# First trip of the FFN up-projection: weight loading in 128-column blocks and a chunk-major loop order

A Trainium2 kernel in Tile, reviewed for correctness before it was run.

## The reference

~~~python
import math
import jax, jax.numpy as jnp
from jax import lax
import numpy as np
D_MODEL = 1024
BATCH = 1
SEQ = 1024
DEPTH = 1
DEC_BATCH = 8
DEC_SEQ = 8
PAST_LEN = 2048
PAGE_SIZE = 128
HEAD_DIM = 64
HEADS_PER_GROUP = 4
ATTN_GROUPS = ((128, 1), (512, 4), (2048, 16))
N_HEADS = HEADS_PER_GROUP * len(ATTN_GROUPS)
ATTN_WIDTH = N_HEADS * HEAD_DIM
ATTN_OUT_WIDTH = HEADS_PER_GROUP * HEAD_DIM
N_BUCKETS = 32
MAX_DISTANCE = 2048
QUERY_BLOCK = 128
POOL_WINDOWS = (2, 4, 8, 16)
POOL_WIDTH = D_MODEL // 2
POOL_GROUP_WIDTH = POOL_WIDTH // len(POOL_WINDOWS)
POOL_STATE = max(POOL_WINDOWS) - 1
D_FF = ((8 * D_MODEL // 3 + 127) // 128) * 128
EPS = 1e-6
IN_WIDTH = 3 * ATTN_WIDTH + POOL_WIDTH + 2 * D_MODEL
IN_SPLITS = (ATTN_WIDTH, 2 * ATTN_WIDTH, 3 * ATTN_WIDTH,
             3 * ATTN_WIDTH + POOL_WIDTH, 3 * ATTN_WIDTH + POOL_WIDTH + D_MODEL)
kernel_name = "hybrid_dilated_attn_pool_macaron_step"
def _rmsnorm(x, g):
    xf = x.astype(jnp.float32)
    y = xf * lax.rsqrt(jnp.mean(xf * xf, axis=-1, keepdims=True) + EPS)
    return (y * g.astype(jnp.float32)).astype(x.dtype)
def _head_rmsnorm(x, g):
    xf = x.astype(jnp.float32)
    y = xf * lax.rsqrt(jnp.mean(xf * xf, axis=-1, keepdims=True) + EPS)
    return (y * g.astype(jnp.float32)[None, None]).astype(x.dtype)
def _swiglu(x, w_up, w_down):
    gate, up = jnp.split(x @ w_up, 2, axis=-1)
    return (jax.nn.silu(gate) * up) @ w_down
def _t5_buckets(distance):
    max_exact = N_BUCKETS // 2
    d = np.asarray(distance, dtype=np.int32)
    ratio = np.log(np.maximum(d, 1).astype(np.float32) / np.float32(max_exact))
    large = max_exact + (ratio / np.float32(math.log(MAX_DISTANCE / max_exact))
                         * (N_BUCKETS - max_exact)).astype(np.int32)
    large = np.minimum(large, N_BUCKETS - 1)
    return np.where(d < max_exact, d, large).astype(np.int32)
def _dilated_attention(q, k, v, past_kv, rel_bias_table):
    B, T = q.shape[:2]
    qb = math.gcd(T, QUERY_BLOCK)
    n_blocks = T // qb
    scale = HEAD_DIM ** -0.5
    neg = jnp.finfo(jnp.float32).min
    kv_new = jnp.stack([k, v], axis=2)
    kv_alls, offsets, biases, new_state = [], [], [], []
    for g, (win, dil) in enumerate(ATTN_GROUPS):
        kv_g = kv_new[:, :, :, g * HEADS_PER_GROUP:(g + 1) * HEADS_PER_GROUP]
        if past_kv is None:
            kv_all = kv_g
            keep = min(win, T)
        else:
            kv_all = jnp.concatenate([past_kv[g].astype(kv_g.dtype), kv_g], axis=1)
            keep = past_kv[g].shape[1]
        new_state.append(kv_all[:, kv_all.shape[1] - keep:])
        kv_alls.append(kv_all)
        offsets.append(kv_all.shape[1] - T)
        dist = dil * np.arange(win // dil + 1)
        biases.append(rel_bias_table[_t5_buckets(dist)][:, g * HEADS_PER_GROUP:(g + 1) * HEADS_PER_GROUP]
                      .astype(jnp.float32))
    def block(i):
        start = i * qb
        q_blk = lax.dynamic_slice_in_dim(q, start, qb, axis=1)
        outs, lses = [], []
        for g, (win, dil) in enumerate(ATTN_GROUPS):
            n_keys = win // dil + 1
            idx = offsets[g] + start + jnp.arange(qb)[:, None] - dil * jnp.arange(n_keys)[None, :]
            valid = idx >= 0
            kv_blk = jnp.take(kv_alls[g], jnp.maximum(idx, 0), axis=1)
            qg = q_blk[:, :, g * HEADS_PER_GROUP:(g + 1) * HEADS_PER_GROUP].astype(jnp.float32)
            logits = jnp.einsum('bqhd,bqjhd->bqjh', qg, kv_blk[:, :, :, 0].astype(jnp.float32)) * scale
            logits = jnp.where(valid[None, :, :, None], logits + biases[g][None, None], neg)
            m = jnp.max(logits, axis=2, keepdims=True)
            p = jnp.exp(logits - m)
            denom = jnp.sum(p, axis=2)
            o = jnp.einsum('bqjh,bqjhd->bqhd', p, kv_blk[:, :, :, 1].astype(jnp.float32)) / denom[..., None]
            outs.append(o)
            lses.append(m[:, :, 0] + jnp.log(denom))
        wts = jax.nn.softmax(jnp.stack(lses, axis=0), axis=0)
        o = jnp.sum(wts[..., None] * jnp.stack(outs, axis=0), axis=0)
        return o.astype(q.dtype)
    o = lax.map(block, jnp.arange(n_blocks))
    o = o.transpose(1, 0, 2, 3, 4).reshape(B, T, ATTN_OUT_WIDTH)
    return o, new_state
def _multiscale_pool(u, past, pos0, w_group, scale):
    B, T, C = u.shape
    ue = jnp.concatenate([past.astype(u.dtype), u], axis=1)
    cs = jnp.cumsum(ue.astype(jnp.float32), axis=1)
    cs = jnp.concatenate([jnp.zeros((B, 1, C), jnp.float32), cs], axis=1)
    pos = pos0 + jnp.arange(T)
    outs = []
    for gi, win in enumerate(POOL_WINDOWS):
        sl = slice(gi * POOL_GROUP_WIDTH, (gi + 1) * POOL_GROUP_WIDTH)
        s = cs[:, POOL_STATE + 1:, sl] - cs[:, POOL_STATE + 1 - win:POOL_STATE + 1 - win + T, sl]
        cnt = jnp.minimum(pos + 1, win).astype(jnp.float32)[None, :, None]
        outs.append(s / cnt - u[:, :, sl].astype(jnp.float32))
    d = jnp.stack(outs, axis=2)
    y = jnp.einsum('btgc,gcd->btgd', d, w_group.astype(jnp.float32)).reshape(B, T, C)
    y = y * scale.astype(jnp.float32)
    return y.astype(u.dtype), ue[:, ue.shape[1] - POOL_STATE:]
def _layer(x, pos0, past_kv, past_pool, w, rel_bias_table):
    B, T, _ = x.shape
    x = x + 0.5 * _swiglu(_rmsnorm(x, w["norm_ffn1"]), w["ffn1_w_up"], w["ffn1_w_down"])
    h = _rmsnorm(x, w["norm_mix"])
    q, k, v, u, g_a, g_b = jnp.split(h @ w["w_in"], IN_SPLITS, axis=-1)
    q = _head_rmsnorm(q.reshape(B, T, N_HEADS, HEAD_DIM), w["q_norm"])
    k = _head_rmsnorm(k.reshape(B, T, N_HEADS, HEAD_DIM), w["k_norm"])
    v = v.reshape(B, T, N_HEADS, HEAD_DIM)
    attn, new_kv = _dilated_attention(q, k, v, past_kv, rel_bias_table)
    pooled, new_pool = _multiscale_pool(u, past_pool, pos0, w["pool_w_group"], w["pool_scale"])
    merged = (jax.nn.sigmoid(g_a) * (attn @ w["w_attn_branch"])
              + jax.nn.sigmoid(g_b) * (pooled @ w["w_pool_branch"]))
    x = x + merged @ w["w_out"]
    x = x + 0.5 * _swiglu(_rmsnorm(x, w["norm_ffn2"]), w["ffn2_w_up"], w["ffn2_w_down"])
    return x, new_kv, new_pool
def setup_inputs(seed: int = 0) -> dict:
    key = jax.random.key(seed)
    ks = jax.random.split(key, 24)
    f32 = jnp.float32
    def nrm(k, shape, s=1.0):
        return jax.random.normal(k, shape, f32) * s
    def gain(k, shape):
        return 1.0 + 0.05 * jax.random.normal(k, shape, f32)
    win_len = [min(win, PAST_LEN) for win, _ in ATTN_GROUPS]
    return {
        "x_prompt": nrm(ks[0], (BATCH, SEQ, D_MODEL)),
        "x_sample": nrm(ks[1], (DEC_BATCH, DEC_SEQ, D_MODEL)),
        "cache_kv_w128": nrm(ks[2], (DEPTH, DEC_BATCH, win_len[0], 2, HEADS_PER_GROUP, HEAD_DIM)),
        "cache_kv_w512": nrm(ks[3], (DEPTH, DEC_BATCH, win_len[1], 2, HEADS_PER_GROUP, HEAD_DIM)),
        "cache_kv_w2048": nrm(ks[4], (DEPTH, DEC_BATCH, win_len[2], 2, HEADS_PER_GROUP, HEAD_DIM)),
        "state_pool": nrm(ks[5], (DEPTH, DEC_BATCH, POOL_STATE, POOL_WIDTH)),
        "rel_bias_table": nrm(ks[6], (N_BUCKETS, N_HEADS), 0.5),
        "norm_ffn1": gain(ks[7], (DEPTH, D_MODEL)),
        "ffn1_w_up": nrm(ks[8], (DEPTH, D_MODEL, 2 * D_FF), D_MODEL ** -0.5),
        "ffn1_w_down": nrm(ks[9], (DEPTH, D_FF, D_MODEL), D_FF ** -0.5),
        "norm_mix": gain(ks[10], (DEPTH, D_MODEL)),
        "w_in": nrm(ks[11], (DEPTH, D_MODEL, IN_WIDTH), D_MODEL ** -0.5),
        "q_norm": gain(ks[12], (DEPTH, N_HEADS, HEAD_DIM)),
        "k_norm": gain(ks[13], (DEPTH, N_HEADS, HEAD_DIM)),
        "pool_w_group": nrm(ks[14], (DEPTH, len(POOL_WINDOWS), POOL_GROUP_WIDTH, POOL_GROUP_WIDTH),
                            POOL_GROUP_WIDTH ** -0.5),
        "pool_scale": gain(ks[15], (DEPTH, POOL_WIDTH)),
        "w_attn_branch": nrm(ks[16], (DEPTH, ATTN_OUT_WIDTH, D_MODEL), ATTN_OUT_WIDTH ** -0.5),
        "w_pool_branch": nrm(ks[17], (DEPTH, POOL_WIDTH, D_MODEL), POOL_WIDTH ** -0.5),
        "w_out": nrm(ks[18], (DEPTH, D_MODEL, D_MODEL), D_MODEL ** -0.5),
        "norm_ffn2": gain(ks[19], (DEPTH, D_MODEL)),
        "ffn2_w_up": nrm(ks[20], (DEPTH, D_MODEL, 2 * D_FF), D_MODEL ** -0.5),
        "ffn2_w_down": nrm(ks[21], (DEPTH, D_FF, D_MODEL), D_FF ** -0.5),
    }
def reference(x_prompt, x_sample, cache_kv_w128, cache_kv_w512, cache_kv_w2048, state_pool,
              rel_bias_table, norm_ffn1, ffn1_w_up, ffn1_w_down, norm_mix, w_in, q_norm, k_norm,
              pool_w_group, pool_scale, w_attn_branch, w_pool_branch, w_out,
              norm_ffn2, ffn2_w_up, ffn2_w_down):
    xp, xs = x_prompt, x_sample
    kv_p, kv_s = ([], [], []), ([], [], [])
    pool_p, pool_s = [], []
    for layer in range(DEPTH):
        w = dict(norm_ffn1=norm_ffn1[layer], ffn1_w_up=ffn1_w_up[layer], ffn1_w_down=ffn1_w_down[layer],
                 norm_mix=norm_mix[layer], w_in=w_in[layer], q_norm=q_norm[layer], k_norm=k_norm[layer],
                 pool_w_group=pool_w_group[layer], pool_scale=pool_scale[layer],
                 w_attn_branch=w_attn_branch[layer], w_pool_branch=w_pool_branch[layer],
                 w_out=w_out[layer], norm_ffn2=norm_ffn2[layer], ffn2_w_up=ffn2_w_up[layer],
                 ffn2_w_down=ffn2_w_down[layer])
        zero_pool = jnp.zeros((xp.shape[0], POOL_STATE, POOL_WIDTH), xp.dtype)
        xp, nkv_p, npool_p = _layer(xp, 0, None, zero_pool, w, rel_bias_table)
        past = (cache_kv_w128[layer], cache_kv_w512[layer], cache_kv_w2048[layer])
        xs, nkv_s, npool_s = _layer(xs, PAST_LEN, past, state_pool[layer], w, rel_bias_table)
        for g in range(len(ATTN_GROUPS)):
            kv_p[g].append(nkv_p[g])
            kv_s[g].append(nkv_s[g])
        pool_p.append(npool_p)
        pool_s.append(npool_s)
    kv128_prompt = jnp.stack(kv_p[0], axis=0)
    kv512_prompt = jnp.stack(kv_p[1], axis=0)
    kv2048_prompt = jnp.stack(kv_p[2], axis=0)
    kv128_sample = jnp.stack(kv_s[0], axis=0)
    kv512_sample = jnp.stack(kv_s[1], axis=0)
    kv2048_sample = jnp.stack(kv_s[2], axis=0)
    pool_prompt = jnp.stack(pool_p, axis=0)
    pool_sample = jnp.stack(pool_s, axis=0)
    return (xp, xs, kv128_prompt, kv512_prompt, kv2048_prompt, pool_prompt,
            kv128_sample, kv512_sample, kv2048_sample, pool_sample)
_drawn_inputs = setup_inputs
def setup_inputs(seed=0):
    import zlib
    import numpy as np
    out = dict(_drawn_inputs(seed))
    spreads = {}
    factors = {'q_norm': 8.0, 'pool_scale': 2.679, 'norm_ffn2': 3.138}
    for name, (base, spread) in spreads.items():
        noise = np.random.default_rng([zlib.crc32(name.encode()), seed]).standard_normal(out[name].shape)
        drawn = base * np.exp(spread * noise) if base else spread * noise
        out[name] = __import__('jax').numpy.asarray(drawn.astype(out[name].dtype))
    for name, factor in factors.items():
        out[name] = (out[name] * factor).astype(out[name].dtype)
    return out
~~~

## The kernel before

This version passed the check below.

Parts that the change does not touch are left out, as marked.

~~~python
import heapq
import math
from contextlib import ExitStack
import numpy as np
import concourse.bass as bass
import concourse.tile as tile
from concourse import mybir
from concourse.masks import make_identity
from concourse._compat import with_exitstack
F32 = mybir.dt.float32
F32R = mybir.dt.float32r
I32 = mybir.dt.int32
AF = mybir.ActivationFunctionType
ALU = mybir.AluOpType
AX = mybir.AxisListType
PSUM = bass.MemoryType.PSUM
DRAM = bass.MemoryType.DRAM
P = 128
D = 1024
KD = D // P
TP = 1024
B = 8
Q = 8
NS = B * Q
T = TP + NS
DFF = 2816
CH = ((0, 360), (360, 360), (720, 368))
AW = 768
OFF_U = 3 * AW
OFF_GA = OFF_U + 512
OFF_GB = OFF_GA + D
EPS = 1e-6
NEG = -1e30
WIN = (128, 512, 2048)
DIL = (1, 4, 16)
KEEP = (128, 512, 1024)
NCLS = (1, 4, 8)
BL = 448
UW = 264
SPACE = 2.7
FD = (4, 3, 3, 2)
CDELAY = 12
VAHEAD, VSPACE = 5, 1.0
def _bias_onehots():
    oh = np.zeros((33, 4 * BL), np.float32)
    def bucket(d):
        ratio = np.log(np.maximum(d, 1).astype(np.float32) / np.float32(16))
        large = 16 + (ratio / np.float32(math.log(2048 / 16)) * 16).astype(np.int32)
        return np.where(d < 16, d, np.minimum(large, 31))
    for a in range(4):
        g = min(a, 2)
        bk = bucket(DIL[g] * np.arange(129, dtype=np.int32))
        for i in range(BL):
# ... lines 54 to 60 left out
            oh[bk[j] if 0 <= j <= 128 else 32, a * BL + i] = 1.0
    return oh
class Interleaver:
    def __init__(self):
        self.clock, self.heap, self.n, self.due = 0.0, [], 0, 0.0
    def spawn(self, gen, delay=0.0):
# ... lines 67 to 70 left out
        else:
            self._step(job)
        return job
    def _push(self, job, dt):
        self.n += 1
# ... lines 76 to 90 left out
    def finish(self, job):
        self.due = self.clock
        while job is not None and not job[1]:
            self._step(job)
@with_exitstack
def body(ctx, tc, x_prompt, x_sample, c128, c512, c2048, state_pool, rel_bias_table,
# ... lines 97 to 100 left out
    V, S, G, PE = nc.vector, nc.scalar, nc.gpsimd, nc.tensor
# ... lines 102 to 107 left out
    const = ctx.enter_context(tc.tile_pool(name="const", bufs=1))
    hp = ctx.enter_context(tc.tile_pool(name="hp", bufs=1))
    wp = ctx.enter_context(tc.tile_pool(name="wp", bufs=3))
    il = Interleaver()
    norms = [None, None, None]
    tmp_pool = [None]
    ps = ctx.enter_context(tc.tile_pool(name="ps", bufs=4, space=PSUM))
    dr = ctx.enter_context(tc.tile_pool(name="dr", bufs=1, space=DRAM))
    def psa():
        return ps.tile([P, 512], F32, tag="a", name="psa")
    def psb():
        return ps.tile([P, 512], F32, tag="b", name="psb")
    def tmp():
        return tmp_pool[0].tile([P, 368], F32, tag="tmp", name="tmp", bufs=8)
    ident = const.tile([P, P], F32, name="ident")
    make_identity(nc, ident)
    halves = const.tile([P, 2], F32, name="halves")
# ... lines 125 to 127 left out
    ones = const.tile([P, P], F32, name="ones")
    V.memset(ones, 1.0)
    gains = const.tile([P, 3, KD], F32, name="gains")
    for i, gn in enumerate((norm_ffn1, norm_mix, norm_ffn2)):
        G.dma_start(out=gains[:, i, :], in_=gn[0].rearrange("(k p) -> p k", p=P))
    psc = const.tile([P, 4], F32, name="psc")
    G.dma_start(out=psc, in_=pool_scale[0].rearrange("(k p) -> p k", p=P))
    gq = const.tile([P, 2, 2, 3], F32, name="gq")
    hm = const.tile([P, 4], F32, name="hm")
    G.dma_start(out=hm, in_=hmask)
    neg = const.tile([NS, NS], F32, name="neg")
    V.memset(neg, NEG)
    h_hi = hp.tile([P, KD, T], F32R, name="h_hi")
    h_lo = hp.tile([P, KD, T], F32R, name="h_lo")
    x_scr = dr.tile([P, KD, T], F32, name="x_scr")
    y_scr = dr.tile([4, P, T], F32, name="y_scr")
    t_scr = dr.tile([2 * KD, P, T], F32, name="t_scr")
    u_scr = dr.tile([TP, 3, UW], F32, name="u_scr")
    q_scr = dr.tile([3, NS, 256], F32, name="q_scr")
    kv_scr = dr.tile([2, 3, NS, 256], F32, name="kv_scr")
    p_scr = dr.tile([NS, 512], F32, name="p_scr")
    o_scr = dr.tile([B * 4 * Q, 64], F32, name="o_scr")
    a_scr = dr.tile([P, 2, T], F32, name="a_scr")
    b_scr = dr.tile([3, NS, 4, 192], F32, name="b_scr")
    f_scr = dr.tile([4, 4, BL], F32, name="f_scr")
    f_rep = dr.tile([4, 4, P, BL], F32, name="f_rep")
    last_load = [None]
    def load(out, in_):
        last_load[0] = nc.sync.dma_start(out=out, in_=in_)
    def pinned_dma(out, in_):
        tc.keep_in_program_order(G.dma_start(out=out, in_=in_))
    copies = []
    for g, w in enumerate(WIN):
        n = (w - 8) * 512
        for b in range(B):
# ... lines 163 to 165 left out
            for i in range(np_):
                ap = [[m // 16, 16], [1, m // 16]]
                o = b * w * 512 + i * m
                copies.append((bass.AP(tensor=dst.tensor, offset=dst.offset + o, ap=ap),
                               bass.AP(tensor=src.tensor, offset=src.offset + o + 8 * 512, ap=ap)))
    copies = copies[::-1]
    def some_copies(n):
        for _ in range(min(n, len(copies))):
            o, i = copies.pop()
            with tc.issue_after(last_load[0].ins):
                nc.sync.dma_start(out=o, in_=i)
    def split(hi, lo, src):
        S.activation(hi, src, AF.Copy)
        V.tensor_tensor(out=lo, in0=src, in1=hi.bitcast(F32), op=ALU.subtract)
    def wtiles():
        return [[wp.tile([P, KD, P], F32R, tag=x, name=x) for x in ("wh", "wl")] for _ in range(2)]
    def wsplit(w, f, sl, raw):
        split(w[f][0][:, sl, :], w[f][1][:, sl, :], raw[:, :, f * P:(f + 1) * P])
    def wunit(src):
        w = wtiles()
        raws = []
        for k0 in range(0, KD, 4):
            raw = wp.tile([P, 4, 256], F32, tag="wr", name="wr", bufs=3)
            load(raw, src[k0 * P:(k0 + 4) * P].rearrange("(k p) n -> p k n", p=P))
            raws.append((raw, slice(k0, k0 + 4)))
        for f in range(2):
            for raw, sl in raws:
                wsplit(w, f, sl, raw)
        return w
    fetched = []
    def fetch(*srcs):
        w = wtiles()
        def steps():
            raws, k = [], 0
            for src in srcs:
                for r in range(0, src.shape[0], 512):
                    m = min(src.shape[0] - r, 512) // P
                    raw = wp.tile([P, 4, 256], F32, tag="wr", name="wr", bufs=3)[:, :m]
                    load(raw, src[r:r + m * P].rearrange("(k p) n -> p k n", p=P))
                    raws.append((raw, slice(k, k + m)))
                    k += m
            for f in range(2):
                for i, (raw, sl) in enumerate(raws):
                    yield FD[2 * f + i]
                    wsplit(w, f, sl, raw)
        fetched.append((w, il.spawn(steps())))
    def taken():
        w, job = fetched.pop(0)
        il.finish(job)
        return w
    def mm3(out, pairs, us=0.0):
        n = len(pairs)
        for i, (lh, ll, rh, rl) in enumerate(pairs):
            if i and us:
# ... lines 220 to 222 left out
            PE.matmul(out, ll, rh, start=False, stop=i == n - 1)
    def proj(w, half, c, hi, lo, ks=(0, KD)):
        if hi is h_hi:
            il.finish(norms[c])
        c0, n = CH[c]
        o = psa()[:, :n]
        wh, wl = w[half]
        mm3(o, [(wh[:, k, :], wl[:, k, :], hi[:, k, c0:c0 + n], lo[:, k, c0:c0 + n])
                for k in range(*ks)], 0.462)
        clock_after[0] += 0.462
        return o
    clock_after = [0.0]
    def go():
        us, clock_after[0] = clock_after[0], 0.0
        il.advance(us)
    def rsqrt(v, y, t):
        V.tensor_scalar(out=t.bitcast(I32), in0=v.bitcast(I32), scalar1=1, scalar2=None,
                        op0=ALU.logical_shift_right)
        V.tensor_scalar(out=y.bitcast(I32), in0=t.bitcast(I32), scalar1=-1, scalar2=0x5f3759df,
# ... lines 242 to 246 left out
    def norm(xt, c, gi):
        c0, n = CH[c]
        accs = []
        for eng, ks in ((V, (0, 1, 2, 3, 4)), (G, (5, 6, 7))):
            acc = tmp()[:, :n]
            S.activation(acc, xt[:, ks[0], c0:c0 + n], AF.Square)
            for k in ks[1:]:
                sq = tmp()[:, :n]
                S.activation(sq, xt[:, k, c0:c0 + n], AF.Square)
                eng.tensor_tensor(out=acc, in0=acc, in1=sq, op=ALU.add)
            accs.append(acc)
        V.tensor_tensor(out=accs[0], in0=accs[0], in1=accs[1], op=ALU.add)
        yield 5.5
# ... lines 260 to 264 left out
        st = tmp_pool[0].tile([P, 3, 3], F32, tag="nst", name="nst", bufs=2)
# ... lines 266 to 269 left out
        for i, (a, m) in enumerate(pieces):
            V.tensor_scalar(out=dg[:, a:a + m], in0=ident[:, P - m:], scalar1=st[:, 1, i:i + 1],
                            scalar2=None, op0=ALU.mult)
        yield 5
        normed(xt, c, gi, dg)
    def normed(xt, c, gi, dg):
        c0, n = CH[c]
        r = psb()[:, :n]
        PE.matmul(r, ones, dg, start=True, stop=True)
        for k in range(KD):
            h = tmp()[:, :n]
            V.scalar_tensor_tensor(out=h, in0=xt[:, k, c0:c0 + n], scalar=gains[:, gi, k:k + 1],
                                   in1=r, op0=ALU.mult, op1=ALU.mult)
            hi = h_hi[:, k, c0:c0 + n]
            S.activation(hi, h, AF.Copy)
            (G if k % 3 == 1 else V).tensor_tensor(out=h_lo[:, k, c0:c0 + n], in0=h,
                                                   in1=hi.bitcast(F32), op=ALU.subtract)
    def ffn(xt, w_up, w_down, ncopy, hook):
        fctx = ExitStack()
        fp = fctx.enter_context(tc.tile_pool(name="fp", bufs=1, side="right"))
        def down(j, hh, hl, last):
            raws, pcs = [], {}
            for f in range(2):
                r = fp.tile([P, D], F32, tag="dr", name="dr", bufs=2)
                load(r, w_down[(2 * j + f) * P:(2 * j + f + 1) * P, :])
                raws.append(r)
            some_copies(ncopy)
            for dq in range(4):
                for f in range(2):
                    ph = fp.tile([P, 256], F32R, tag="dh", name="dh", bufs=8)
                    pl = fp.tile([P, 256], F32R, tag="dl", name="dl", bufs=8)
                    split(ph, pl, raws[f][:, dq * 256:(dq + 1) * 256])
                    pcs[dq, f] = (ph, pl)
            def one(d, c):
                c0, n = CH[c]
                o = psb()[:, :n]
                sl = slice((d % 2) * P, (d % 2 + 1) * P)
                mm3(o, [(pcs[d // 2, f][0][:, sl], pcs[d // 2, f][1][:, sl],
                         hh[:, f, c0:c0 + n], hl[:, f, c0:c0 + n]) for f in range(2)])
                xd = xt[:, d, c0:c0 + n]
                V.scalar_tensor_tensor(out=xd, in0=o, scalar=0.5, in1=xd, op0=ALU.mult, op1=ALU.add)
                il.advance(0.92)
            if last:
                for c in range(3):
                    for d in range(KD):
                        one(d, c)
                        hook(c, d)
            else:
                for d in range(KD):
                    for c in range(3):
                        one(d, c)
        def gate(w, f, c):
            o = proj(w, f, c, h_hi, h_lo)
            t = tmp()[:, :CH[c][1]]
            S.activation(t, o, AF.Silu)
            go()
            return t
        def up(w, f, c, t, hh, hl):
            c0, n = CH[c]
            o = proj(w, f, c, h_hi, h_lo)
            V.tensor_tensor(out=t, in0=t, in1=o, op=ALU.mult)
            split(hh[:, f, c0:c0 + n], hl[:, f, c0:c0 + n], t)
            go()
        prev = None
        for j in range(11):
            wg = wunit(w_up[:, j * 256:(j + 1) * 256])
            sil = {}
            if prev is not None:
                for f in range(2):
                    for c in range(3):
                        sil[f, c] = gate(wg, f, c)
                down(*prev, False)
            wu = wunit(w_up[:, DFF + j * 256:DFF + (j + 1) * 256])
            hh = fp.tile([P, 2, T], F32R, tag="hh", name="hh")
            hl = fp.tile([P, 2, T], F32R, tag="hl", name="hl")
            if prev is None:
                for f in range(2):
                    for c in range(3):
                        up(wu, f, c, gate(wg, f, c), hh, hl)
            else:
                for f in range(2):
                    for c in range(3):
                        up(wu, f, c, sil[f, c], hh, hl)
            prev = (j, hh, hl)
        down(*prev, True)
        fctx.close()
    ntile = 9
    xctx = ExitStack()
    xpool = xctx.enter_context(tc.tile_pool(name="xpool", bufs=1))
    xt = xpool.tile([P, KD, T], F32, name="xt")
    tmp_pool[0] = xctx.enter_context(tc.tile_pool(name="tp", bufs=1))
    bctx = ExitStack()
    bp = bctx.enter_context(tc.tile_pool(name="bp", bufs=1, side="right"))
    tb = bp.tile([33, 12], F32, name="tb")
    oh = bp.tile([33, 4 * BL], F32, name="oh")
    def biases():
        V.memset(tb[32:33, :], NEG)
        G.dma_start(out=tb[0:32, :], in_=rel_bias_table)
        G.dma_start(out=oh, in_=onehots)
        for g in range(4):
            o = psb()[0:4, :BL]
            hs = 4 * min(g, 2)
            PE.matmul(o, tb[:, hs:hs + 4], oh[:, g * BL:(g + 1) * BL], start=True, stop=True)
            fr = bp.tile([4, BL], F32, tag="fr", name="fr", bufs=3)
            V.tensor_copy(fr, o)
            G.dma_start(out=f_scr[g], in_=fr)
            if g != 2:
                G.dma_start(out=f_rep[g], in_=fr.unsqueeze(1).to_broadcast([4, P, BL]))
    ictx = ExitStack()
    ip = ictx.enter_context(tc.tile_pool(name="ip", bufs=1, side="right"))
    st = ip.tile([P, 3, ntile], F32, name="ist")
    V.memset(st, 1.0)
    xns = []
    for t in range(ntile):
        rows = P if t < 8 else NS
        xn = ip.tile([P, D], F32, tag="xn", name="xn", bufs=7)
        load(xn[:rows], xp[t * P:(t + 1) * P, :] if t < 8 else xs)
        xns.append(xn)
    for c, (c0, n) in enumerate(CH):
        tiles = range(3 * c, 3 * c + 3)
        for t in tiles:
            rows = P if t < 8 else NS
            sq = ip.tile([P, D], F32, tag="sq", name="sq", bufs=1)
            S.activation(sq[:rows], xns[t][:rows], AF.Square, accum_out=st[:rows, 0, t:t + 1])
            for hf in range(2):
                o = psb()
                for k in range(4):
                    kk = hf * 4 + k
                    PE.transpose(out=o[:, k * rows:(k + 1) * rows],
                                 in_=xns[t][:rows, kk * P:(kk + 1) * P],
                                 identity=ident[:rows, :rows])
                o = o[:, :4 * rows].rearrange("p (k r) -> p k r", k=4)
                dst = xt[:, hf * 4:hf * 4 + 4, t * P:t * P + rows]
# ... lines 403 to 410 left out
        dg = ip.tile([P, 368], F32, tag="dg", name="dg", bufs=2)[:, :n]
        t0 = c0
        while t0 < c0 + n:
            t, a = t0 // P, t0 % P
            m = min(P - a, c0 + n - t0)
            V.tensor_scalar(out=dg[:, t0 - c0:t0 - c0 + m], in0=ident[:, a:a + m],
                            scalar1=st[:, 1, t:t + 1], scalar2=None, op0=ALU.mult)
            t0 += m
        normed(xt, c, 0, dg)
# ... lines 420 to 423 left out
    def fbias(g, off, ap):
        return bass.AP(tensor=f_scr.tensor, offset=f_scr.offset + g * 4 * BL + off, ap=ap)
    for g in range(3):
        G.dma_start(out=b_scr[g][:, :, P:], in_=neg.unsqueeze(1).to_broadcast([NS, 4, NS]))
# ... lines 428 to 439 left out
    def hook1(c, d):
        if d < KD - 1:
            return
        spill(c)
        norms[c] = il.spawn(norm(xt, c, 1))
    ffn(xt, ffn1_w_up[0], ffn1_w_down[0], 2, hook1)
    qctx = ExitStack()
    qp = qctx.enter_context(tc.tile_pool(name="qp", bufs=2, side="right"))
    def xq():
        return qp.tile([P, 512], F32, tag="xq", name="xq", bufs=3)
    pctx = ExitStack()
    pp = pctx.enter_context(tc.tile_pool(name="pp", bufs=1, side="right"))
    ups = [pp.tile([P, 16 + TP], F32, name=f"up{i}") for i in range(4)]
    uss = [pp.tile([P, B, 23], F32, name=f"us{i}") for i in range(4)]
    pa = [pp.tile([P, 16 + TP], F32, name=f"pa{i}") for i in range(2)]
    pas = [pp.tile([P, B, 23], F32, name=f"pas{i}") for i in range(2)]
    wgr = pp.tile([P, 4, P], F32, name="wgr")
    rc = pp.tile([P, 15], F32, name="rc")
# ... lines 458 to 464 left out
    pinned_dma(out=pool_s[0][:, 0:7, :], in_=state_pool[0][:, 8:15, :])
    wus = [wunit(wi[:, OFF_U:OFF_U + 256])]
    for c, gi in [(c, gi) for i in range(2) for c in range(3) for gi in (2 * i, 2 * i + 1)]:
            c0, n = CH[c]
            if (c, gi) == (0, 1):
                wus.append(wunit(wi[:, OFF_U + 256:OFF_U + 512]))
            o = proj(wus[gi // 2], gi % 2, c, h_hi, h_lo)
            np_ = min(n, TP - c0)
# ... lines 473 to 479 left out
    sp = sctx.enter_context(tc.tile_pool(name="sp", bufs=1))
    s_new = sp.tile([NS, 3, 4, NS], F32, name="s_new")
    sc = [sp.tile([P, NS * 4], F32, name=f"sc{g}") for g in range(3)]
    def pooling():
# ... lines 484 to 491 left out
        for gi in range(4):
            PE.transpose(out=op[:15, gi * P:(gi + 1) * P], in_=ups[gi][:, 16 + TP - 15:16 + TP],
                         identity=ident)
            uc = pp.tile([P, NS], F32, tag="uc", name="uc", bufs=2)
# ... lines 496 to 505 left out
        for gi in range(4):
# ... lines 507 to 518 left out
            d = pp.tile([P, T], F32, tag="d", name="d")
# ... lines 520 to 528 left out
            for c0, n in CH:
                o = psb()[:, :n]
                PE.matmul(o, wgr[:, gi, :], d[:, c0:c0 + n], start=True, stop=True)
                y = pp.tile([P, 368], F32, tag="y", name="y", bufs=2)[:, :n]
# ... lines 533 to 552 left out
    def token_rows(dst, g, t):
        if g == 0:
            return dst[t * P:(t + 1) * P]
        if g == 1:
            r = t // 2 + 512 * (t % 2)
            return dst[r:r + 509:4]
        return dst[t:t + 1017:8]
    def store_kv(g, t, kind, tl):
        if t == 8:
            G.dma_start(out=kv_scr[kind, g], in_=tl[:NS, :])
            G.dma_start(out=kvs[g][:, WIN[g] - Q:WIN[g], kind * 256:(kind + 1) * 256],
                        in_=kv_scr[kind, g].rearrange("(b q) d -> b q d", q=Q))
            return
        if g == 0 and t < 7 or g == 1 and t % 2 == 0:
            return
        dst = kvp[g][:, kind, :]
        if g == 0:
# ... lines 570 to 574 left out
    def qkv(g, gp, follow):
        qT = gp.tile([P, 2, TP], F32, name="qT")
        kT = gp.tile([P, 2, TP], F32, name="kT")
        vs = gp.tile([P, 8, 256], F32, name="vs")
        rq = gp.tile([P, 36], F32, name="rq")
        qs = qp.tile([P, 2, NS], F32, tag="qs", name="qs", bufs=1)
        ks = qp.tile([P, 2, NS], F32, tag="ks", name="ks", bufs=1)
        jobs = []
        for kind in range(3):
# ... lines 584 to 586 left out
            for f in range(2):
                if kind:
                    raws.append(rp.tile([P, T], F32, tag="raw", name="raw"))
                if kind < 2:
                    sqs.append(rp.tile([P, T], F32, tag="raw", name="sqs"))
# ... lines 592 to 603 left out
            if kind == 0:
                jobs.append(il.spawn(queries(g, sqs, rq, qs), 2))
            elif kind == 1:
                jobs.append(il.spawn(keys(g, raws, sqs, kT, ks), 2))
            else:
                jobs.append(il.spawn(values_of(g, raws, vs), 2))
        def tail():
            for job in jobs:
                il.finish(job)
            for i in range(2):
# ... lines 614 to 618 left out
                V.tensor_tensor(out=s_new[:, g, i::2, :], in0=o.rearrange("p (h k) -> p h k", h=2),
                                in1=rq[:NS, 32 + i:36:2].unsqueeze(2).to_broadcast([NS, 2, NS]),
                                op=ALU.mult)
            return
            yield
        return qT, kT, vs, rq, il.spawn(tail(), 13)
    def token_major(raw, tiles):
        o = psb()
        rows = P if len(tiles) == 2 else NS
        for i, t in enumerate(tiles):
            for a in range(2):
                PE.transpose(out=o[:rows, i * 256 + a * P:i * 256 + (a + 1) * P],
                             in_=raw[a][:, t * P:t * P + rows], identity=ident)
        il.clock += 0.22 * len(tiles)
        return o[:rows, :len(tiles) * 256]
    TILES = [(0, 1), (2, 3), (4, 5), (6, 7), (8,)]
    def head_norms(sqs, y):
# ... lines 636 to 642 left out
        st = qp.tile([P, 2, 36], F32, tag="st", name="st", bufs=2)
# ... lines 644 to 649 left out
    def by_head(y, tiles, rows):
        c = slice(4 * tiles[0], 4 * tiles[-1] + 4)
        return y[:rows, c].unsqueeze(2).to_broadcast([rows, 4 * len(tiles), 64])
    def queries(g, sqs, rq, qs):
        head_norms(sqs, rq)
# ... lines 655 to 664 left out
    def keys(g, raws, sqs, kT, ks):
        rk = qp.tile([P, 36], F32, tag="rk", name="rk", bufs=1)
# ... lines 667 to 669 left out
        def back(tiles, xn):
            nt, rows = len(tiles), xn.shape[0]
            tr = psb()
            for i in range(nt):
# ... lines 674 to 680 left out
        for tiles in TILES:
# ... lines 682 to 687 left out
            for i, t in enumerate(tiles):
                store_kv(g, t, 0, xn[:, i * 256:(i + 1) * 256])
            pending.append((tiles, xn))
            yield 1.8
            if len(pending) > 1:
                back(*pending.pop(0))
        yield 1.2
# ... lines 695 to 708 left out
    def attention(g, qkvs):
# ... lines 710 to 712 left out
        bias = ap.tile([P, 4, nb], F32, tag="bias", name="bias", bufs=1)
# ... lines 714 to 716 left out
        def scores(t):
            if g == 0 and t > 0 or g == 1 and t % 2:
                kt = (t - 1, t)
            else:
                kt = (t,)
            nk = len(kt) * P
            k0 = kt[0] * P
            s = ap.tile([P, 4, nk], F32, tag="s", name="s")
            us = ap.tile([P, UW], F32, tag="us", name="us")
            os_ = [psb()[:, :2 * nk] for _ in range(2)]
            for a in range(2):
                for i in range(2):
                    r = slice(64 * i, 64 * i + 64)
                    PE.matmul(os_[i][:, a * nk:(a + 1) * nk], qT[r, a, t * P:(t + 1) * P],
                              kT[r, a, k0:k0 + nk], start=True, stop=True)
            for i, o in enumerate(os_):
                for a in range(2):
# ... lines 734 to 738 left out
            V.tensor_reduce(out=nm, in_=s, axis=AX.X, op=ALU.max)
            V.tensor_scalar(out=nm, in0=nm, scalar1=-1.0, scalar2=None, op0=ALU.mult)
            for h in range(4):
                S.activation(s[:, h, :], s[:, h, :], AF.Exp, bias=us[:, 256 + h:257 + h],
                             accum_out=us[:, 260 + h:261 + h])
            return kt, s, us
        def weights(kt, s, us):
            pts = []
            for i in range(len(kt)):
# ... lines 748 to 751 left out
                pt = ap.tile([P, 512], F32, tag="pt", name="pt")
                if i == 0:
                    S.activation(pt, o, AF.Copy)
                else:
                    V.tensor_copy(pt, o)
                pts.append(pt)
            return pts
        def values(t, kt, us, pts):
            o = psb()[:, :256]
            for h in range(4):
                for i, k in enumerate(kt):
                    PE.matmul(o[:, h * 64:(h + 1) * 64], pts[i][:, h * P:(h + 1) * P],
                              vs[:, k, h * 64:(h + 1) * 64], start=i == 0, stop=i == len(kt) - 1)
            S.activation(us[:, :256], o, AF.Copy)
            G.dma_start(out=token_rows(u_scr[:, g, :], g, t), in_=us)
        prev = None
        for t in range(9):
            cur = scores(t) if t < 8 else None
            if t < 8:
                il.clock += 0.0017 * 1000 * len(cur[0]) / 2
            yield 2.0
            if prev is not None:
                pts = weights(*prev)
                il.clock += 0.5 * len(prev[0])
                yield 1.5
                values(t - 1, prev[0], prev[2], pts)
                il.clock += 0.45 * len(prev[0])
            prev = cur
    q_ready = [False] * 3
    def sample_scores():
# ... lines 782 to 789 left out
        for g in (2, 1, 0):
            while not q_ready[g]:
                yield 3
            for b in range(B):
                kt = None
                for q0 in range(0, Q, 2):
                    nr = min(NCLS[g], 2)
                    r0 = q0 % NCLS[g] if g else 0
                    if g or kt is None:
                        kt = s1.tile([P, nr, 256], F32, tag="kt", name="kt", bufs=4)
                        load(kt, cview(g, b, r0, nr, 0))
                    qb = s1.tile([P, 2, 256], F32, tag="qb", name="qb", bufs=4)
                    t0 = b * Q + q0
                    load(qb, bass.AP(tensor=q_scr.tensor,
                                     offset=q_scr.offset + (g * NS + t0) * 256,
                                     ap=[[0, P], [256, 2], [1, 256]]))
                    loaded.append((g, t0, kt, qb))
                    if len(loaded) > 3:
                        multiply(*loaded.pop(0))
                    yield -SPACE
        for step in loaded:
            multiply(*step)
    def cview(g, b, r, nr, kind):
        off = (b * WIN[g] + r) * 512 + kind * 256
        return bass.AP(tensor=caches[g].tensor, offset=caches[g].offset + off,
                       ap=[[DIL[g] * 512, P], [512, nr], [1, 256]])
    def combine(cp):
        for t in range(8):
            o = cp.tile([P, 256], F32, tag="co", name="co")
            rt = cp.tile([P, 3, UW], F32, tag="rt", name="rt")
            load(rt, u_scr[t * P:(t + 1) * P])
            st = cp.tile([P, 32], F32, tag="cst", name="cst")
            nm, e, den = st[:, 0:4], st[:, 4:16].rearrange("p (g h) -> p g h", g=3), st[:, 16:20]
# ... lines 823 to 840 left out
            if t:
                combined(cp, t - 1, prev)
            prev = o
            yield 3
        yield 3
        combined(cp, 7, prev)
    def combined(cp, t, o):
        tr = psb()[:, :256]
        for i in range(2):
            PE.transpose(out=tr[:, i * P:(i + 1) * P], in_=o[:, i * P:(i + 1) * P], identity=ident)
        av = cp.tile([P, 2, P], F32, tag="av", name="av")
        S.activation(av, tr.rearrange("p (a x) -> p a x", a=2), AF.Copy)
        G.dma_start(out=a_scr[:, :, t * P:(t + 1) * P], in_=av)
    def sample():
        sm = ExitStack()
        pt_p = sm.enter_context(tc.tile_pool(name="pt_p", bufs=1))
        pz = [pt_p.tile([P, B, NCLS[g], Q, 4], F32, name=f"pz{g}") for g in range(3)]
        pn = pt_p.tile([NS, 3, B * 32], F32, name="pn")
        G.memset(pz[1], 0.0)
        G.memset(pz[2], 0.0)
        with tc.tile_pool(name="s2", bufs=1, side="right") as s2:
            s = s2.tile([NS, 4, 576], F32, name="s")
            bb = s2.tile([NS, 3, 4, 192], F32, name="bb")
            load(bb, b_scr.rearrange("g t h k -> t g h k"))
            yield 4
            for g in range(3):
# ... lines 867 to 875 left out
            nm = s2.tile([NS, 4], F32, name="nm")
            den = s2.tile([NS, 4], F32, name="den")
            V.tensor_reduce(out=nm, in_=s, axis=AX.X, op=ALU.max)
            V.tensor_scalar(out=nm, in0=nm, scalar1=-1.0, scalar2=None, op0=ALU.mult)
            for h in range(4):
                S.activation(s[:, h, :], s[:, h, :], AF.Exp, bias=nm[:, h:h + 1],
# ... lines 882 to 909 left out
        with tc.tile_pool(name="s3", bufs=1, side="right") as s3:
            v_new = s3.tile([NS, 3, 256], F32, name="v_new")
            load(v_new, kv_scr[1].rearrange("g t d -> t g d"))
            steps = [(j, g, r) for j in range(2) for g in range(3) for r in range(NCLS[g])]
            def fetch_values(si):
                if si < len(steps):
                    j, g, r = steps[si]
                    vt = s3.tile([P, 4, 256], F32, tag="vt", name="vt", bufs=VAHEAD + 1)
                    load(vt, bass.AP(tensor=caches[g].tensor,
                                     offset=caches[g].offset + (4 * j * WIN[g] + r) * 512 + 256,
                                     ap=[[DIL[g] * 512, P], [WIN[g] * 512, 4], [1, 256]]))
                    ahead.append(vt)
            ahead = []
            for si in range(VAHEAD):
# ... lines 924 to 926 left out
            for si, (j, g, r) in enumerate(steps):
# ... lines 928 to 941 left out
                if (g, r) == (2, 7):
                    t = s3.tile([P, 4, 64], F32, tag="t", name="t")
                    V.tensor_tensor(out=t, in0=o.rearrange("p (h d) -> p h d", h=4),
                                    in1=hm.unsqueeze(2).to_broadcast([P, 4, 64]), op=ALU.mult)
                    os_ = s3.tile([P, 64], F32, tag="os", name="os", bufs=2)
# ... lines 947 to 949 left out
            on = s3.tile([NS, 256], F32, name="on")
            load(on, o_scr.rearrange("(t h) d -> t (h d)", h=4))
            yield 8
            tr = psb()[:, :2 * NS]
# ... lines 954 to 956 left out
            av = s3.tile([P, 2, NS], F32, name="av8")
# ... lines 958 to 962 left out
    rp = rctx.enter_context(tc.tile_pool(name="rp", bufs=4))
    ga_p = ctx_a.enter_context(tc.tile_pool(name="ga_p", bufs=1))
    pool_job = il.spawn(pooling(), 4)
    for x, gn in enumerate((q_norm, k_norm)):
        for g in range(3):
            pinned_dma(out=gq[:, x, :, g], in_=bass.AP(tensor=gn.tensor, offset=gn.offset + g * 256,
                                                       ap=[[1, P], [P, 2]]))
    V.tensor_scalar(out=gq[:, 0], in0=gq[:, 0], scalar1=0.125, scalar2=None, op0=ALU.mult)
    fetch(wi[:, 512:768])
    kq = qkv(2, ga_p, wi[:, 256:512])
    il.finish(pool_job)
    pctx.close()
    gb_p = ctx_b.enter_context(tc.tile_pool(name="gb_p", bufs=1))
    actx = ExitStack()
    ap = actx.enter_context(tc.tile_pool(name="ap", bufs=2, side="right"))
    s1ctx = ExitStack()
    s1 = s1ctx.enter_context(tc.tile_pool(name="s1", bufs=2, side="right"))
# ... lines 980 to 990 left out
    def second_half():
# ... lines 992 to 997 left out
        cp = cmctx.enter_context(tc.tile_pool(name="cmb", bufs=2))
        smp.extend([il.spawn(sample()), il.spawn(combine(cp), CDELAY)])
    yctx = ExitStack()
    y_p, y_job, ya = None, None, []
    def merge_inputs():
        for c0, n in CH:
            for i in range(6):
                t = y_p.tile([P, 368], F32, tag="yl", name="yl", bufs=3)[:, :n]
                load(t, y_scr[i, :, c0:c0 + n] if i < 4 else a_scr[:, i - 4, c0:c0 + n])
                yield -0.8
                split(ya[0][:, i, c0:c0 + n], ya[1][:, i, c0:c0 + n], t)
    def merge_start():
        if not smp:
            second_half()
        il.finish(smp[0])
# ... lines 1013 to 1015 left out
        pool = yctx.enter_context(tc.tile_pool(name="y_p", bufs=1))
        for x in ("hi", "lo"):
            ya.append(pool.tile([P, 6, T], F32R, name="y_" + x))
        gate_pool = yctx.enter_context(tc.tile_pool(name="c_p", bufs=2))
        return pool, gate_pool
    tabs = []
    def gates(d):
        tab = [c_p.tile([P, T], F32, tag=f"t{x}", name=f"t{x}") for x in range(2)]
        for x in range(2):
            load(tab[x], t_scr[x * KD + d])
        tabs.append(tab)
    def merge_weights(i):
        sl = slice(i * 256, (i + 1) * 256)
        return [w_pool_branch[0][:, sl], w_attn_branch[0][:, sl]]
    for i in range(8):
        w = taken()
        for f in range(2):
            for c, (c0, n) in enumerate(CH):
                if f == 0 and c == 1:
                    if i < 7:
                        fetch(wi[:, OFF_GA + (i + 1) * 256:OFF_GA + (i + 2) * 256])
                    else:
                        fetch(*merge_weights(0))
                        if y_p is None:
                            y_p, c_p = merge_start()
                            y_job = il.spawn(merge_inputs())
# ... lines 1042 to 1046 left out
                go()
                if not smp and sjob[1] and att[1]:
                    second_half()
                if y_p is None and smp and smp[0][1] and smp[1][1]:
                    y_p, c_p = merge_start()
                    y_job = il.spawn(merge_inputs())
    il.finish(y_job)
    qctx.close()
    for i in range(4):
        w = taken()
        for f in range(2):
            d = 2 * i + f
            tab = tabs.pop(0)
            if d < KD - 1:
                gates(d + 1)
            for c, (c0, n) in enumerate(CH):
# ... lines 1063 to 1073 left out
                V.tensor_tensor(out=ta, in0=ta, in1=tb, op=ALU.add)
                split(h_hi[:, d, c0:c0 + n], h_lo[:, d, c0:c0 + n], ta)
                go()
    norms[:] = [None, None, None]
    yctx.close()
    tmp_pool[0] = ctx.enter_context(tc.tile_pool(name="tp2", bufs=1, side="right"))
    xpool = ctx.enter_context(tc.tile_pool(name="xpool2", bufs=1))
    xt = xpool.tile([P, KD, T], F32, name="xt")
    for c0, n in CH:
        load(xt[:, :, c0:c0 + n], x_scr[:, :, c0:c0 + n])
    def out_proj(w, f, d, c):
        c0, n = CH[c]
# ... lines 1086 to 1088 left out
        go()
    pend = [None, None, None]
    for i in range(4):
        w = taken()
# ... lines 1093 to 1101 left out
    out_p = ctx.enter_context(tc.tile_pool(name="out_p", bufs=7))
    def emit_outs():
        while outs:
            c, d = outs.pop(0)
            lo = CH[c - 1][0] + CH[c - 1][1] if c else 0
            for t in range(ntile):
                rows = P if t < 8 else NS
                if not lo < t * P + rows <= CH[c][0] + CH[c][1]:
                    continue
                o = psa()[:rows, :256]
# ... lines 1112 to 1114 left out
                y = (out_p.tile([P, 256], F32, tag="yo", name="yo") if d < 4 else
# ... lines 1116 to 1122 left out
    def hook2(c, d):
        emit_outs()
        if d % 2:
            outs.append((c, d - 1))
    ffn(xt, ffn2_w_up[0], ffn2_w_down[0], 2, hook2)
    emit_outs()
    some_copies(len(copies))
_INS = ["x_prompt", "x_sample", "cache_kv_w128", "cache_kv_w512", "cache_kv_w2048", "state_pool",
        "rel_bias_table", "norm_ffn1", "ffn1_w_up", "ffn1_w_down", "norm_mix", "w_in", "q_norm",
        "k_norm", "pool_w_group", "pool_scale", "w_attn_branch", "w_pool_branch", "w_out",
        "norm_ffn2", "ffn2_w_up", "ffn2_w_down"]
_OUTS = [((1, 1024, 1024), "float32"), ((8, 8, 1024), "float32"),
# ... lines 1135 to 1138 left out
def _constants():
    hmask = (np.arange(P)[:, None] % 4 == np.arange(4)[None, :]).astype(np.float32)
    return [("onehots", _bias_onehots()), ("hmask", hmask)]
def kernel(**inputs):
    import concourse.bacc as bacc
# ... lines 1144 to 1147 left out
    for name, a in [(n, np.ascontiguousarray(inputs[n])) for n in _INS] + _constants():
        arrays[f"in_{name}_dram"] = a
        args.append(nc.dram_tensor(f"in_{name}_dram", a.shape, mybir.dt.from_np(a.dtype),
                                   kind="ExternalInput").ap())
    for i, (shape, dtype) in enumerate(_OUTS):
        args.append(nc.dram_tensor(f"out_{i}_dram", shape, mybir.dt.from_np(np.dtype(dtype)),
# ... lines 1154 to 1156 left out
    r = run_bass_kernel_spmd(nc, [arrays], core_ids=[0])
    return tuple(r.results[0][f"out_{i}_dram"] for i in range(len(_OUTS)))
~~~

## The change

The first trip of each FFN should start its matmuls sooner. Gate and up weights now arrive as 128-column blocks, so the first products need two blocks rather than two whole 256-column units. Token chunks become the outer loop, so both halves of chunk 0 run before chunk 1's norm is needed. All four weight blocks stay live across that loop, so the fourth is placed in the FFN's own pool because `wp` holds three per tag.

~~~diff
--- before.py
+++ after.py
@@ -329,23 +329,35 @@
             o = proj(w, f, c, h_hi, h_lo)
             V.tensor_tensor(out=t, in0=t, in1=o, op=ALU.mult)
             split(hh[:, f, c0:c0 + n], hl[:, f, c0:c0 + n], t)
             go()
+        def wblock(c0, pool):
+            w = [pool.tile([P, KD, P], F32R, tag=x, name=x) for x in ("wh", "wl")]
+            raw = wp.tile([P, KD, P], F32, tag="wr", name="wr", bufs=3)
+            load(raw, w_up[:, c0:c0 + P].rearrange("(k p) n -> p k n", p=P))
+            for k0 in range(0, KD, 4):
+                split(w[0][:, k0:k0 + 4, :], w[1][:, k0:k0 + 4, :], raw[:, k0:k0 + 4, :])
+            return w
         prev = None
         for j in range(11):
-            wg = wunit(w_up[:, j * 256:(j + 1) * 256])
             sil = {}
-            if prev is not None:
+            if prev is None:
+                wg, wu = [wblock(0, wp)], [wblock(DFF, wp)]
+            else:
+                wg = wunit(w_up[:, j * 256:(j + 1) * 256])
                 for f in range(2):
                     for c in range(3):
                         sil[f, c] = gate(wg, f, c)
                 down(*prev, False)
-            wu = wunit(w_up[:, DFF + j * 256:DFF + (j + 1) * 256])
+                wu = wunit(w_up[:, DFF + j * 256:DFF + (j + 1) * 256])
             hh = fp.tile([P, 2, T], F32R, tag="hh", name="hh")
             hl = fp.tile([P, 2, T], F32R, tag="hl", name="hl")
             if prev is None:
-                for f in range(2):
-                    for c in range(3):
+                for c in range(3):
+                    for f in range(2):
+                        if len(wg) == f:
+                            wg.append(wblock(P, wp))
+                            wu.append(wblock(DFF + P, fp))
                         up(wu, f, c, gate(wg, f, c), hh, hl)
             else:
                 for f in range(2):
                     for c in range(3):
~~~

## The check

The check is the build for the chip, then a run in the instruction-level simulator with its race detector on. The run must end, and the outputs must be finite and agree with the reference within bounds. The ways it can end:

A. it passes
B. a data race: two accesses to the same memory (SBUF, PSUM or DRAM) that nothing orders, a PSUM bank conflict among them
C. a semaphore race: a wait that different increments can meet, or an increment or clear that is not ordered with a wait and can change what the wait sees
D. deadlock or hang: instructions wait on each other for ever, whether the build finds the cycle, the simulator stops, or the run times out
E. NaN or inf turns up in an output or on the way
F. wrong values: finite, but they differ from the reference by more than the check allows
G. a read of memory that was never written or still holds another tile's data, or an access out of bounds
H. the build refuses the kernel: no space, an operand or instruction that the hardware rules do not allow, or a check of the builder such as low-precision accumulation
I. the chip stops the program with an error

## The review, before the run

Only trip `j == 0` of `ffn` changes, in both FFNs. Later trips make the same calls in the same order.

**SBUF space (least trusted).** `wblock(DFF + P, fp)` adds tags `wh` and `wl` to `fp`, 4096 B each, so 8192 B per partition.
- `fp` was `dr` 8192 + `dh` 8192 + `dl` 8192 + `hh` 8704 + `hl` 8704 = 41984. It becomes 50176.
- The second FFN is the tighter one: const about 1536, `hp` 69632, `wp` 36864, `tp2` about 11904, `xpool2` 34816, `out_p` 7168, `fp` 50176. The sum is about 212096.
- The Trainium skill's SBUF page gives 224 KiB active and about 208 KiB (212992) after the default descriptor scratch. That leaves only about 900 B. A separate `dg` tag in the hidden lines of `norm`, or a second `out_p` tag, would exceed it.
- The earlier version already built with a larger footprint. While `ap` and `s1` are open, const, `hp` and `wp` hold 108032, `sp` 6144, `rp` 17408, `ga_p` and `gb_p` 49472, and `qp` about 7900.
- In the same phase `kt` and `qb` take 16384, and `ap` takes at least 12000 even with 128-key tiles. That is over 217000, so the limit in this build must be above 212992. The FFN phase then has room.

**Weight slots.** `wp` has three slots each for `wh` and `wl`.
- Trip 0 takes three (gate 0, up 0, gate 1). The fourth block (up 1) sits in `fp`, whose tags are separate and written once per FFN.
- All four must live until `c == 2`, and they do without eviction.
- In the second FFN the last `out_proj` unit may still hold two slots. Its matmuls are emitted earlier, so they drain.
- Trip 1's `wunit` needs two slots, and every reader of the old blocks is already emitted. The old code wrote up-half 1 ahead of the matmuls that freed its slot. The new order has no such forward wait.

**Staging slots.** `raw` is `[P, KD, P]`, 4096 B, the same as `[P, 4, 256]` under tag `wr`. The fourth raw reuses the first, whose two splits depend only on free weight slots. No cycle.

**Indices.**
- Gate columns are 0 and `P`; up columns are `DFF` and `DFF + P`. These are the same columns as halves 0 and 1 of the two old units.
- The rearrange gives `[128, 8, 128]`, matching `raw`. The two splits cover k 0–3 and 4–7, so both outputs are fully written.
- `len(wg) == f` is true only at `c == 0, f == 1`, so exactly one append to each list.
- `proj` reads `wh, wl = w[half]`, which fits a list of `[wh, wl]` pairs.

**`hh` and `hl`.** All six (f, c) regions are still written before `down(*prev, ...)` reads them. Only the order differs.

**Norm jobs.** `proj` calls `il.finish(norms[c])` before reading `h_hi` for chunk c, so changing the loop order cannot read an unnormalised chunk. Chunks are still first reached as 0, 1, 2.

**`tmp` ring.** `up(wu, f, c, gate(wg, f, c), hh, hl)` still holds one gate tile. Each suspended norm holds about one tile (an accumulator or perhaps `dg`). The live count stays well under eight.

**PSUM.** `gate` and `up` each take one `psa` bank, evacuated by Silu or by the multiply, with four banks. `mm3`'s accumulation is unchanged.

**Ordering and races.** No manual semaphore is added, and Tile orders load, split and matmul through the tiles. `some_copies` uses `last_load`, which `down` has just set.

**Numerics.** Products, splits and K order are unchanged, so values should be identical.

Chances: A 0.88, B 0.01, C 0.01, D 0.02, E 0.005, F 0.01, G 0.01, H 0.05, I 0.005.

Forecast: A

## The result

The version passed the check. It also gave the right result on a Trainium2 chip.

## Which parts matter

Each of these was run through the same check:

- the change without its part at lines 342 to 342 (from `wu = wunit(w_up[:, DFF + j * 256:DFF + (j + 1) * 256])`) of the kernel before: deadlocked ("DeadlockException: Deadlock detected! / Tile wh_582 (needed by I-586, InstActivation from kernel.py::178) is waiting for a slot of tag 'wh' (without tag= or offset=, a tile's tag is its name) of pool 'wp' (bufs=3); all of that tag's slots are held by wh_493, wh_509, wh_511. / Tile wr_1285 (needed by I-1286, InstDMACopy from kernel.py::156) is waiting for a slot of tag 'wr' (without tag= or offset=, a tile's tag is its name) of pool 'wp' (bufs=3); all of that tag's slots are held by wr_584, wr_877, wr_879.")
- the change without its part at lines 346 to 347 (from `for f in range(2):`) of the kernel before: was refused by the build ("IndexError: list index out of range /   line 454, in body: ffn(xt, ffn1_w_up[0], ffn1_w_down[0], 2, hook1) /   line 357, in ffn: up(wu, f, c, gate(wg, f, c), hh, hl)")

## Why

**Weight slots decide this version.** Pool `wp` has `bufs=3`, so it holds three `wh` and three `wl`. The new loop `for c in range(3):` outside `for f in range(2):` uses gate half 0, up half 0, gate half 1 and up half 1 in every chunk. All four pairs must therefore live until `c == 2`. Three come from `wp`, and the fourth comes from `wu.append(wblock(DFF + P, fp))`, whose tags belong to another pool. That pool writes them once per FFN and is closed by `fctx.close()`.

**The run with line 342 restored shows the edge.** There, `wu = wunit(...)` also runs in trip 0 and replaces the one-block list, so both up halves come from `wp`. The tool numbers can be counted, assuming tiles and instructions share one counter and `mm3` issues three matmuls per pair.
- A `wblock` takes 8 numbers: three tiles, one load and four split instructions. A `wunit` takes 16.
- `wh_493` is then gate half 0, and 501 is the up block that no matmul reads. `wh_509` and `wh_511` are the two up halves.
- `hh` and `hl` take two numbers from 525. One `gate` takes 27 and one `up` takes 28, which reaches 582.
- `wh_582` is therefore gate half 1, requested at `c == 0, f == 1`.

In code order the three holders are written before the waiter `wh_582`. The holders' last reads come after the waiter: `wh_493` and `wh_509` are read again at `c == 1` and `c == 2`. `wh_511` is first read by a matmul in the `up` that follows `gate(wg, 1, 0)`.

Those later products also need `psa` tiles, and tiles of tag `a` are first written in code order, behind the product that needs `wh_582`. So the waiter waits for slots that only work behind it can free.

The `wr` line of the message follows from this. `wr_584` is the waiter's own raw block and cannot be split. By the same count, `wr_877` and `wr_879` belong to trip 1's gate unit and `wr_1285` to trip 1's up unit.

**Why the old order lived with four pairs in three slots.** With `f` outermost, gate half 0 had its last read before up half 1 was first needed. Loading up half 1 could wait for that slot. Chunk-major order removes this slack, and the block in `fp` replaces it.

**The append is required.** With the old loop restored, the two appends disappear and the lists keep one element. The build stops with `IndexError: list index out of range` at the `up(wu, f, c, gate(wg, f, c), hh, hl)` line. The test `len(wg) == f` holds only at `c == 0, f == 1`, so each list gains exactly its second half, before its first use.

**Values.** The columns `0`, `P`, `DFF` and `DFF + P` are the halves of the old 256-column units. Both k ranges of each block are split, and the K order inside `proj` is unchanged. Every (f, c) region of `hh` and `hl` is still written before `down` reads it. Swapping `P` and `DFF`, or splitting only one k range, would break this (not run).

**Norms and staging.** `proj` calls `il.finish(norms[c])` before it reads `h_hi`, and chunks are first reached as 0, 1, 2 in either order. A raw block has the same 4096 B as before, and its slot is free after its splits.

**Not settled.** The 8192 B added to `fp` fits, since the build passed, but no message gives the margin. Putting the fourth block in `wp` by itself was not run, although the deadlocked run has the same four live pairs. No timing is shown, so any gain in speed is open.

## On a chip

A simulator pass leaves open what the chip carries over between kernels: the Trainium skill's PSUM page says the written-bits and data persist, within one process, from whatever ran before on that core. The change leaves the accumulation flags of `mm3` as they were, and this version gave the right result on a Trainium2 chip. Whether the first trip starts sooner there rests on nothing shown.

## The review in hindsight

The forecast was right. The deciding step was "All four must live until `c == 2`, and they do without eviction", together with placing the fourth block in `fp` under separate tags. The run that put both up halves in `wp` deadlocked on exactly that four-pair set.

The remark that the old code "wrote up-half 1 ahead of the matmuls that freed its slot" was also sound, and it names the forward wait that the old order had with three slots.

One step rests on lines that are not printed. The review ranked SBUF space as the least trusted place and concluded that the limit "must be above 212992" by adding up pools taken to be open together in another phase. The passing build shows that the tiles fit. The sharper edge was the slot count: in the run with line 342 restored, one more live pair in `wp` stopped the build. The review handled it correctly, counting three slots and three blocks taken from them.

## What to carry to other kernels

When a loop order is swapped, recount how many tiles of each tag stay live across the new outer loop and compare that with `bufs`. A ring that was one slot short can work while an early tile dies before the late one is needed, and deadlock once all are read in every outer trip. If one tile too many must stay live, a separate pool or tag can remove that wait, provided the space is there. Where blocks are created lazily inside the loop, check that the creation moves together with the loop order.
